# A change to a kernel

A Trainium2 kernel in Tile for eight cores. Each change is traced through the code before it is run; then its result is given, and at the end why.

## The inputs

From the reference program:

~~~python
D_MODEL = 2048
BATCH = 1
SEQ = 1024
DEPTH = 2
HEAD_DIM = 128
WIDTH_A = D_MODEL // 2
WIDTH_B = D_MODEL // 2
N_HEADS_A = WIDTH_A // HEAD_DIM
N_HEADS_B = WIDTH_B // HEAD_DIM
CHUNK = 128
Q_BLOCK = 128
SSM_WIDTH = D_MODEL // 2
SSM_GROUP = 16
SSM_GROUPS = SSM_WIDTH // SSM_GROUP
SSM_STATE = 64
EPS = 1e-6
DT_MIN = 1e-3
DT_MAX = 1e-1
kernel_name = "hybrid_sgu_stickbreak_s5_adaln"
_drawn_inputs = setup_float32
def setup_float32(seed: int = 0) -> dict:
    key = jax.random.key(0)
    ks = jax.random.split(key, 24)
    n_even = (DEPTH + 1) // 2
    n_odd = DEPTH // 2
    d = D_MODEL
    nrm = jax.random.normal
    w_in_ab_cols = 3 * WIDTH_A + 4 * WIDTH_B
    log_dt = jax.random.uniform(ks[20], (n_odd, SSM_GROUPS), minval=math.log(DT_MIN), maxval=math.log(DT_MAX))
    n_idx = jnp.arange(SSM_STATE, dtype=jnp.float32)
    return {
        "x": nrm(ks[0], (BATCH, SEQ, d)),
        "c": nrm(ks[1], (BATCH, d)),
        "ln_pre_g": 1.0 + 0.02 * nrm(ks[2], (DEPTH, d)),
        "ln_post_g": 1.0 + 0.02 * nrm(ks[3], (DEPTH, d)),
        "w_mod": nrm(ks[4], (DEPTH, d, 3 * d)) * d ** -0.5,
        "b_mod": 0.02 * nrm(ks[5], (DEPTH, 3 * d)),
        "w_in_ab": nrm(ks[6], (n_even, d, w_in_ab_cols)) * d ** -0.5,
        "w_out_ab": nrm(ks[7], (n_even, WIDTH_A + WIDTH_B, d)) * (WIDTH_A + WIDTH_B) ** -0.5,
        "sgu_norm_g": 1.0 + 0.02 * nrm(ks[8], (n_even, WIDTH_A)),
        "sgu_w": nrm(ks[9], (n_even, N_HEADS_A, CHUNK, CHUNK)) * CHUNK ** -0.5,
        "sgu_b": 1.0 + 0.02 * nrm(ks[10], (n_even, N_HEADS_A, CHUNK)),
        "w_in_ssm": nrm(ks[11], (n_odd, d, 2 * SSM_WIDTH)) * d ** -0.5,
        "w_out_ssm": nrm(ks[12], (n_odd, SSM_WIDTH, d)) * SSM_WIDTH ** -0.5,
        "lam_re": -0.5 + 0.01 * nrm(ks[13], (n_odd, SSM_GROUPS, SSM_STATE)),
        "lam_im": math.pi * n_idx + 0.01 * nrm(ks[14], (n_odd, SSM_GROUPS, SSM_STATE)),
        "b_re": nrm(ks[15], (n_odd, SSM_GROUPS, SSM_STATE, SSM_GROUP)) * (2 * SSM_GROUP) ** -0.5,
        "b_im": nrm(ks[16], (n_odd, SSM_GROUPS, SSM_STATE, SSM_GROUP)) * (2 * SSM_GROUP) ** -0.5,
        "c_re": nrm(ks[17], (n_odd, SSM_GROUPS, SSM_GROUP, SSM_STATE)) * (2 * SSM_STATE) ** -0.5,
        "c_im": nrm(ks[18], (n_odd, SSM_GROUPS, SSM_GROUP, SSM_STATE)) * (2 * SSM_STATE) ** -0.5,
        "d_skip": nrm(ks[19], (n_odd, SSM_WIDTH)),
        "log_dt": log_dt,
        "w_glu": nrm(ks[21], (n_odd, SSM_WIDTH, SSM_WIDTH)) * SSM_WIDTH ** -0.5,
        "b_glu": 0.02 * nrm(ks[22], (n_odd, SSM_WIDTH)),
    }
def setup_float32(seed=0):
    import zlib
    import numpy as np
    out = dict(_drawn_inputs(seed))
    spreads = {}
    factors = {'ln_pre_g': 2.723,
     'ln_post_g': 3.915,
     'sgu_norm_g': 144.712,
     'sgu_b': 86.394,
     'lam_re': 200.0,
     'b_glu': 8.0,
     'lam_im': 16.772,
     'b_re': 30.496,
     'b_im': 27.74,
     'c_re': 28.632,
     'c_im': 30.802,
     'log_dt': 21.604}
    for name, (base, spread) in spreads.items():
        noise = np.random.default_rng([zlib.crc32(name.encode()), seed]).standard_normal(out[name].shape)
        drawn = base * np.exp(spread * noise) if base else spread * noise
        out[name] = __import__('jax').numpy.asarray(drawn.astype(out[name].dtype))
    for name, factor in factors.items():
        out[name] = (out[name] * factor).astype(out[name].dtype)
    return out
def setup_inputs():
    return {k: jnp.asarray(v).astype(jnp.bfloat16) for k, v in setup_float32(0).items()}
~~~

## The kernel

This version passes the check below. Parts that the changes do not touch are left out, as marked.

~~~python
import math
import numpy as np
import ml_dtypes
import concourse.bass as bass
from concourse.libnrt import PhysicalAddress, get_dma_mask_from_physical, logical_to_physical_core_id
from concourse import mybir
BF = mybir.dt.bfloat16
F32 = mybir.dt.float32
A = mybir.AluOpType
AF = mybir.ActivationFunctionType
ds = bass.ds
GROUP = [list(range(8))]
EPS = 1e-6
TAP = None
OFF = {"gg1": 38.5, "yg": 30, "jr": 18, "yg2": 22, "junk": 26, "xn": 30, "xnT": 34, "fr": 0, "fk": 2.25, "sn": 4.5, "cs": 6.75, "mg": 9, "pwr": 9.25, "pwi": 9.5, "br_": 10.25, "bi_": 10.5, "tb": 10.75, "bb0": 11, "bb1": 11.5, "CT0": 12, "CT1": 12.5, "cm0": 13, "cm1": 14, "cm2": 15, "cm3": 16, "cn": 17, "bre": 17.5, "bim": 17.75, "WBn": 39.75, "qT": 0, "kT": 2, "vt": 4, "ga": 6, "gu": 6, "vh": 8, "sbz": 10, "mixa": 12, "mixb": 14, "sza": 16, "sg": 18, "keep": 19, "beta": 27, "Sx": 31, "w": 35.5, "wT": 37.5, "ra": 0, "rb": 2, "tt": 19, "dg": 21, "jk": 19, "jq": 16, "on_t": 22, "fs": 18, "xn1": 0, "h1": 4, "usend": 8, "urecv": 10, "sz": 12, "zsg": 14, "X": 16, "m4": 18, "n4": 18, "Xp": 22, "Gs": 26, "Hs": 28, "gsend": 30.5, "grecv": 32.5, "y2": 34.5, "gsz": 36.5, "sgl": 14, "jk2": 18}
W8 = ("core_a", "core_b", "hbm")
def input_shard_spec():
    s8 = (None, W8)
    return {
        "x": (None, W8, None),
        "sgu_norm_g": s8,
        "sgu_w": (None, W8, None, None),
# ... lines 23 to 32 left out
def _consts():
    i = np.arange(128)
    ident = np.eye(128)
    neg = np.where(i[None, :] >= i[:, None], -1e30, 0.0)
    tril = np.where(i[None, :] <= i[:, None], 1.0, 0.0)
    ints = np.broadcast_to(i[None, :], (128, 128))
    bd = np.where((i[:, None] // 64) == (np.arange(32)[None, :] // 16), 1.0, 0.0)
    return np.concatenate([ident, neg, tril, ints, bd], 1).astype(ml_dtypes.bfloat16)
def tap(nc, name, ap):
    if TAP is not None and name in TAP:
        d = nc.dram_tensor("tap_" + name, list(ap.shape), ap.dtype)
        nc.sync.dma_start(out=d[tuple(slice(None) for _ in ap.shape)], in_=ap)
def kernel(tc, ins, outs):
    nc = tc.nc
    PE, ACT, DVE, POOL, SP = nc.tensor, nc.scalar, nc.vector, nc.gpsimd, nc.sync
    out = outs[0]
    mm = PE.matmul
    cinl = nc.inline_tensor(_consts())
    KB = 1024
# ... lines 52 to 57 left out
    ):
        if True:
            def pst(shape=(128, 512), dt=F32):
                return ps.tile(list(shape), dt, name="ps", tag="ps")
            def bt(shape, off, name):
                return big.tile(shape, BF, name=name, offset=off)
            def ct(shape, dt, name):
                return cst.tile(shape, dt, name=name)
            def t1(shape, dt, name, bufs=1, o=None):
                return ph.tile(shape, dt, name=name, bufs=bufs, offset=int((OFF[name] if o is None else o) * KB))
            def fl(t):
                return t[:].rearrange("p a b -> p (a b)")
            def c2(t):
                return t.rearrange("p (R i) -> p R i", i=2)
# ... lines 72 to 77 left out
            rowA = ct([50, 128], BF, "rowA")
            rowL = ct([32, 128], BF, "rowL")
            rowB = ct([96, 128], BF, "rowB")
            ldt = ct([4, 2], BF, "ldt")
            ws = ct([128, 128], BF, "ws")
            wsT = ct([128, 128], BF, "wsT")
            brow = ct([128, 128], BF, "brow")
            bre = t1([128, 4, 16], BF, "bre")
            bim = t1([128, 4, 16], BF, "bim")
            cn = t1([128, 2, 2, 64], BF, "cn")
            def tiles_of(name):
                return ins[name][:, :].rearrange("l (k p) -> (l k) p", p=128)
            ACT.dma_start(out=rowC[:], in_=ins["c"][0].rearrange("(k p) -> k p", p=128))
            ACT.dma_start(out=cc_[:], in_=cinl[:, :])
# ... lines 92 to 94 left out
            small1 = [
                (rowA[0:32], tiles_of("ln_post_g")),
                (rowA[32:40], tiles_of("b_glu")),
                (rowA[40:41], ins["d_skip"][:, :]),
                (rowA[41:42], ins["sgu_norm_g"][:, :]),
                (rowA[42:46], ins["lam_re"][0].rearrange("(p g) n -> p (g n)", g=2)),
                (rowA[46:50], ins["lam_im"][0].rearrange("(p g) n -> p (g n)", g=2)),
            ]
            small2 = [
                (ldt[:], ins["log_dt"][0].rearrange("(p g) -> p g", g=2)),
                (ws[:], ins["sgu_w"][0, 0]),
                (cn[:, 0, 0, :], ins["c_re"][0].rearrange("g c n -> (g c) n")),
                (cn[:, 1, 0, :], ins["c_im"][0].rearrange("g c n -> (g c) n")),
            ]
            small3 = [
                (bre[:], ins["b_re"][0].rearrange("(p g) n c -> (g n) p c", g=2)),
                (bim[:], ins["b_im"][0].rearrange("(p g) n c -> (g n) p c", g=2)),
                (brow[:], ins["sgu_b"][0, 0].partition_broadcast(128)),
            ]
            ident, neg, tril = cc_[:, 0:128], cc_[:, 128:256], cc_[:, 256:384]
            ints, bdm = cc_[:, 384:512], cc_[:, 512:544]
            wm0 = bt([128, 16, 4, 128], 0, "wm0")
            wmsrc = [ins["w_mod"][l].rearrange("(k p) (s c) -> p k s c", p=128, s=3) for l in range(2)]
            for k4 in range(4):
                for sg in range(2):
                    SP.dma_start(
                        out=wm0[:, 4 * k4 : 4 * k4 + 4, 2 * sg : 2 * sg + 2, :].rearrange("p k i c -> p k (i c)"),
                        in_=wmsrc[0][:, 4 * k4 : 4 * k4 + 4, sg, ds(spid * 256, 256)],
                    )
            win = [bt([128, 4, 7, 128], 96 * KB + 7 * KB * q, f"win{q}") for q in range(4)]
            wsrc = ins["w_in_ab"][0].rearrange("(k p) (s c) -> p k s c", p=128, s=7)
            def load_win(q, segs):
                for s in segs:
                    SP.dma_start(out=win[q][:, :, s, :], in_=wsrc[:, 4 * q : 4 * q + 4, s, ds(spid * 128, 128)])
            def gate(ap):
                POOL.memset(ap, 0.0)
            nhalf = ct([128, 16], F32, "nhalf")
# ... lines 132 to 135 left out
            DVE.memset(ones[:], 1.0)
            def rstd_of(ss, n, name):
                w = ss.shape[1]
                ms = ct([128, w], F32, name + "_ms")
                r = ct([128, w], F32, name)
                DVE.tensor_scalar(ms[:], ss, 1.0 / n, EPS, A.mult, A.add)
                POOL.tensor_tensor(r[:], ms[:], nhalf[:, 0:w], A.pow)
                return r
            NP = [(0, 2), (2, 2), (4, 4), (8, 4), (12, 4)]
            hTt = [bt([128, 8, n, 128], 64 * KB + 2 * KB * k, f"hT{i}") for i, (k, n) in enumerate(NP)]
            def hv(kt):
                for i, (k, n) in enumerate(NP):
                    if k <= kt < k + n:
                        return hTt[i][:, :, kt - k, :]
# ... lines 150 to 165 left out
            for o_, i_ in small1 + small2:
                ACT.dma_start(out=o_, in_=i_)
            modg = ct([128, 8, 4], F32, "modg")
            pm = pst()
            def mod0(k0, k1):
                for kt in range(k0, k1):
                    for i in range(4):
                        mm(
                            pm[:, i : i + 1], wm0[:, kt, i, :], cond[:, kt : kt + 1],
                            start=(kt == 0 and i == 0), stop=(kt == 15), skip_group_check=True,
                        )
            mod0(0, 4)
            with tc.collective(replica_groups=GROUP, shared_outs=[h[:] for h in hTt] + [modg[:]], sems=6) as cc:
# ... lines 179 to 204 left out
                mod0(4, 16)
                mods = ct([128, 4], F32, "mods")
                DVE.tensor_copy(mods[:], pm[:, 0:4])
                KT = ct([128, 8, 128], BF, "KT")
# ... lines 209 to 211 left out
                def piece(q):
                    k, n = NP[q]
                    incs[q] = cc.remote_dma_broadcast_einops(
                        hTt[q][:].rearrange("p R k t -> p R (k t)"),
                        xnT[:, k : k + n, :].rearrange("p k t -> p (k t)"),
                        remote_sem=cc.sems[q], repeat="R p f -> S p R f",
                    )
                def wait(q):
                    cc.wait_inc(cc.sems[q], incs[q], acquire=[hTt[q][:]])
                def arrived(q):
                    POOL.tensor_copy(dum[0:1, q : q + 1], hTt[q][0:1, 0, 0, 0:1])
# ... lines 223 to 228 left out
                wait(0)
                cc.wait_inc(cc.sems[5], im, acquire=[modg[:]])
                arrived(0)
                piece(1)
# ... lines 233 to 246 left out
                wait(4)
                POOL.memset(KT[:], 0.0)
            for s in (6, 0, 2):
                for q in range(4):
# ... lines 251 to 258 left out
            WO = list(zip([8, 9, 10, 11, 12, 13, 14, 15, 0, 1, 2, 3, 4, 5, 6, 7],
                          [48, 52, 56, 60, 0, 4, 8, 12, 16, 20, 24, 28, 32, 36, 40, 44]))
            wout = {}
            for k, o in WO:
                wout[k] = bt([128, 2048], o * KB, f"wout{k}")
                SP.dma_start(out=wout[k][:], in_=ins["w_out_ab"][0, k * 128 : k * 128 + 128, :])
            tpa = pst((128, 1024), BF)
            PE.transpose(tpa[:, 0:50], rowA[0:50, :], ident[0:50, 0:50])
            DVE.tensor_copy(colA[:, 48:98], tpa[:, 0:50])
            DVE.tensor_tensor(ws[:], ws[:], tril, A.mult)
            tpw = pst((128, 1024), BF)
            PE.transpose(tpw[:, 0:128], ws[:], ident)
            DVE.tensor_copy(wsT[:], tpw[:, 0:128])
            dtc = ct([128, 4], F32, "dtc")
            ldx = ct([4, 2, 64], BF, "ldx")
            DVE.tensor_copy(ldx[:], ldt[:].unsqueeze(2).to_broadcast([4, 2, 64]))
            tpd = pst((128, 1024), BF)
            PE.transpose(tpd[:, 0:4], ldx[:].rearrange("p g n -> p (g n)"), ident[0:4, 0:4])
            DVE.tensor_copy(dtc[:], tpd[:, 0:4])
            ACT.activation(dtc[:], dtc[:], AF.Exp)
            for o_, i_ in small3:
                ACT.dma_start(out=o_, in_=i_)
            DVE.tensor_copy(cn[:, :, 1, :], cn[:, :, 0, :])
            CT = [ct([128, 4, 32], F32, f"CT{i}") for i in range(2)]
            for i in range(2):
                tpc = pst((128, 1024), BF)
                PE.transpose(tpc[:, 0:128], cn[:, i].rearrange("p a n -> p (a n)"), ident)
                DVE.tensor_tensor(
                    CT[i][:], tpc[:, 0:128].rearrange("p (q c) -> p q c", q=4),
                    bdm.unsqueeze(1).to_broadcast([128, 4, 32]), A.mult,
                )
# ... lines 290 to 294 left out
            def apply(k0, k1):
                for kt in range(k0, k1):
                    v = hv(kt)
                    DVE.tensor_scalar(v, v, G0[:, kt : kt + 1], sh0[:, kt : kt + 1], A.mult, A.add)
            CA = ct([128, 9, 2, 4, 32], BF, "CA")
# ... lines 300 to 322 left out
            def tables():
                lr, li = colA[:, 90:94], colA[:, 94:98]
                def s4(name, w=4):
                    return ct([128, w], F32, "s4" + name)
                lrdt, th, kk, rt, ft = s4("a"), s4("b"), s4("c"), s4("d"), s4("e")
                MAGIC = 12582912.0
                TWO_PI = 2.0 * math.pi
# ... lines 330 to 366 left out
                SC = TWO_PI * (1.0 - 3e-7)
# ... lines 368 to 395 left out
                def b16(t):
                    return t[:].unsqueeze(2).to_broadcast([128, 4, 16])
# ... lines 398 to 469 left out
            S_ = 1.0 / math.sqrt(128.0)
# ... lines 471 to 475 left out
            def silu_to(dst, p, nm):
                sg = t1([128, 512], BF, nm, 1 if nm == "sg" else 2)
                ACT.activation(sg[:], p[:], AF.Sigmoid)
                DVE.tensor_tensor(dst, p[:], sg[:], A.mult)
            def proj2(seg, hf, fin):
                p = pst()
                for kt in range(16):
                    mm(
                        p[:], win[kt // 4][:, kt % 4, seg, :], hv(kt)[:, 4 * hf : 4 * hf + 4, :],
                        start=(kt == 0), stop=(kt == 15),
                    )
                    if kt == 15:
                        fin(p)
                    if kt % 4 == 3:
                        yield
            def gelus(ps_):
                for hf in range(2):
                    ACT.activation(gu[:, 512 * hf : 512 * hf + 512], ps_[hf][:], AF.Gelu_apprx_tanh)
            def p2all():
                for hf in (1, 0):
                    yield from proj2(6, hf, lambda p, hf=hf: silu_to(sbz[:, 512 * hf : 512 * hf + 512], p, "sg"))
                au = []
                yield from proj2(0, 0, au.append)
                yield from proj2(0, 1, lambda p: gelus(au + [p]))
                for hf in range(2):
                    yield from proj2(2, hf, lambda p, hf=hf: silu_to(sza[:, 512 * hf : 512 * hf + 512], p, "sg"))
            p2 = p2all()
            def fill(n):
                for _ in range(n):
                    next(p2, None)
            st = {}
            def attn_z(i):
                L = (i + 1) * 128
                keep = t1([128, 1024], F32, "keep", 2)
                beta = t1([128, 1024], BF, "beta", 2)
                Sx = t1([128, 1026], BF, "Sx", 2)
                w = t1([128, 1024], BF, "w")
                st[i] = w
                for c0 in range(0, L, 512):
                    n = min(512, L - c0)
                    z = pst()
                    last = c0 + n == L
                    if last:
                        mm(z[:, n - 128 : n], ident, neg, start=True, stop=False, skip_group_check=True)
                    mm(z[:, 0:n], qT[:, i * 128 : i * 128 + 128], kT[:, c0 : c0 + n], start=not last, stop=True,
                       skip_group_check=True)
                    ACT.activation(keep[:, c0 : c0 + n], z[:, 0:n], AF.Sigmoid, scale=-S_)
                    ACT.activation(beta[:, c0 : c0 + n], z[:, 0:n], AF.Sigmoid, scale=S_)
                DVE.memset(Sx[:, L + 1 : L + 2], 1.0)
                DVE.tensor_tensor_scan(
                    Sx[:, 1 : L + 1][:, ::-1], keep[:, 0:L][:, ::-1], zero[:].to_broadcast([128, L]), 1.0, A.mult, A.add
                )
                DVE.tensor_tensor(w[:, 0:L], beta[:, 0:L], Sx[:, 2 : L + 2], A.mult)
            def attn_t(i):
                L = (i + 1) * 128
                w = st[i]
                wT = t1([128, 1024], BF, "wT")
                st[i] = wT
                tp = pst((128, 1024), BF)
                for kb in range(i + 1):
                    PE.transpose(tp[:, kb * 128 : kb * 128 + 128], w[:, kb * 128 : kb * 128 + 128], ident)
                ACT.copy(wT[:, 0:L], tp[:, 0:L])
            def attn_o(i):
                wT = st[i]
                o = pst()
                for kb in range(i + 1):
                    mm(o[:, 0:128], vt[:, kb, :], wT[:, kb * 128 : kb * 128 + 128], start=(kb == 0), stop=(kb == i))
                DVE.tensor_tensor(mixb[:, i, :], o[:, 0:128], sbz[:, i * 128 : i * 128 + 128], A.mult)
# ... lines 544 to 546 left out
            def sgu_a():
                for n in range(8):
                    jk = t1([128, 128], BF, "jk", 2)
                    DVE.scalar_tensor_tensor(
                        jk[:], ga[:, n, :], 1.0, ga[:, n, :], A.mult, A.mult, accum_out=ssv[:, n : n + 1]
                    )
                rsv = rstd_of(ssv[:], 128, "rsv")
                tts["r"] = rsv
            def sgu_b():
                rsv = tts["r"]
                for n in range(8):
                    DVE.tensor_scalar(vh[:, n, :], ga[:, n, :], rsv[:, n : n + 1], None, A.mult)
            def sgu_s(hf):
                s_ = pst()
                for j in range(4):
                    mm(s_[:, j * 128 : j * 128 + 128], vh[:, 4 * hf + j, :], wsT[:], start=(j == 0), stop=True,
                       skip_group_check=True)
                mv = mixa[:, 4 * hf : 4 * hf + 4, :]
                DVE.scalar_tensor_tensor(
                    mv, s_[:].rearrange("p (n t) -> p n t", n=4), colA[:, 89:90],
                    brow[:].unsqueeze(1).to_broadcast([128, 4, 128]), A.mult, A.add,
                )
            def mixa_mul(hf, t):
                mv = mixa[:, 4 * hf : 4 * hf + 4, :].rearrange("p n t -> p (n t)")
                DVE.tensor_tensor(mv, mv, t[:, 512 * hf : 512 * hf + 512], A.mult)
            modr = ct([128, 8], F32, "modr")
            modrg = ct([128, 8, 8], F32, "modrg")
            def mod_rest():
                pr = pst()
                for kt in range(16):
                    for i in range(8):
                        mm(
                            pr[:, i : i + 1], wmr[:, kt, i, :], cond[:, kt : kt + 1],
                            start=(kt == 0 and i == 0), stop=(kt == 15), skip_group_check=True,
                        )
                    if kt % 4 == 3:
                        yield
                DVE.tensor_copy(modr[:], pr[:, 0:8])
                with tc.collective(replica_groups=GROUP, shared_outs=[modrg[:]], sems=1) as cc:
                    ir = cc.remote_dma_broadcast_einops(
                        modrg[:], modr[:], remote_sem=cc.sems[0], repeat="R p f -> S p R f"
                    )
                    cc.wait_inc(cc.sems[0], ir, acquire=[modrg[:]])
            sgu_a()
            attn_z(7)
            attn_z(6)
            fill(6)
            sgu_b()
            mr = mod_rest()
            order = [7, 6, 5, 4, 3, 2, 1, 0]
            for n_, i in enumerate(order):
                attn_t(i)
                fill(1)
                attn_o(i)
                if n_ + 2 < 8:
                    attn_z(order[n_ + 2])
                if i in (6, 5, 4, 3):
                    next(mr)
                if i == 4:
                    sgu_s(0)
                    sgu_s(1)
                fill(1)
                if i == 3:
                    next(mr, None)
                if i == 1:
                    mixa_mul(0, gu)
                    mixa_mul(1, gu)
            for _ in p2:
                pass
            mixa_mul(0, sza)
            mixa_mul(1, sza)
            tap(nc, "mixb", mixb[:])
            tap(nc, "mixa", mixa[:])
            ra = t1([128, 8, 128], BF, "ra")
            rb = t1([128, 8, 128], BF, "rb")
            with tc.collective(replica_groups=GROUP, shared_outs=[rb[:], ra[:]], sems=2) as cc:
                ib = cc.remote_dma_broadcast_einops(rb[:], mixb[:], remote_sem=cc.sems[0], rearrange="R p S f -> S p R f")
                ia = cc.remote_dma_broadcast_einops(ra[:], mixa[:], remote_sem=cc.sems[1], rearrange="R p S f -> S p R f")
                cc.wait_inc(cc.sems[0], ib, acquire=[rb[:]])
                cc.wait_inc(cc.sems[1], ia, acquire=[ra[:]])
            wu = [bt([128, 1024], 64 * KB + 2 * KB * k, f"wu{k}") for k in range(16)]
            wz = [bt([128, 1024], 96 * KB + 2 * KB * k, f"wz{k}") for k in range(16)]
            gate(wu[0][0:1, 0:1])
            for k in range(16):
                SP.dma_start(out=wu[k][:], in_=ins["w_in_ssm"][0, k * 128 : k * 128 + 128, 0:1024])
            for k in range(16):
                SP.dma_start(out=wz[k][:], in_=ins["w_in_ssm"][0, k * 128 : k * 128 + 128, 1024:2048])
            gg = [ct([128, 2048], BF, "gg0"), t1([128, 2048], BF, "gg1")]
            sh1 = ct([128, 16], F32, "sh1")
# ... lines 636 to 638 left out
            DVE.tensor_tensor(G1[:], G1[:], colA[:, 32:48], A.mult)
            def gates(l, i0, b0):
                gc = ct([128, 16], F32, f"gc{l}")
                DVE.tensor_tensor(c2(gc[:]), modrg[:, :, i0 : i0 + 2], c2(colB[:, b0 : b0 + 16]), A.add)
                DVE.tensor_tensor(gc[:], gc[:], colA[:, 48 + 16 * l : 64 + 16 * l], A.mult)
                gch = ct([128, 16], BF, f"gch{l}")
                DVE.tensor_copy(gch[:], gc[:])
                for b4 in range(4):
                    pg = pst()
                    for j in range(4):
                        kt = 4 * b4 + j
                        mm(
                            pg[:, j * 128 : j * 128 + 128], gch[:, kt : kt + 1].to_broadcast([128, 128]), ident,
                            start=(j == 0), stop=True, skip_group_check=True,
                        )
                    ACT.copy(gg[l][:, 512 * b4 : 512 * b4 + 512], pg[:])
            yps = [pst() for _ in range(4)]
            WK = [k for k, o in WO]
            def lt0(k):
                return (ra if k < 8 else rb)[:, k % 8, :]
# ... lines 659 to 672 left out
            for b in range(4):
                c = slice(512 * b, 512 * b + 512)
                for n_, k in enumerate(WK[10:]):
                    mm(yps[b][:], lt0(k), wout[k][:, c], start=False, stop=(n_ == 5))
                jq = t1([128, 512], BF, "jq", 2)
                ACT.activation(jq[:], yps[b][:], AF.Square, accum_out=ssy[:, b : b + 1])
                DVE.tensor_tensor(yg[:, c], yps[b][:], gg[0][:, c], A.mult)
                jq = t1([128, 512], BF, "jq", 2)
                ACT.activation(jq[:], yg[:, c], AF.Square, accum_out=syy[:, b : b + 1])
                if b == 3:
                    sst = ct([128, 1], F32, "sst")
                    DVE.tensor_reduce(sst[:], ssy[:], mybir.AxisListType.X, A.add)
                    rsy0 = rstd_of(sst[:], 2048, "rsy0")
                jr = t1([128, 512], BF, "jr", 2)
                DVE.scalar_tensor_tensor(jr[:], yg[:, c], 2.0, x_sb[:, c], A.mult, A.mult, accum_out=sxy[:, b : b + 1])
# ... lines 688 to 696 left out
            h1 = t1([128, 16, 128], BF, "h1")
            pu = [pst() for _ in range(2)]
            gates(1, 6, 80)
            WB = ct([128, 8, 2, 128], BF, "WB")
            for h in range(2):
                tpx = pst((128, 1024), BF)
                for j in range(8):
                    PE.transpose(tpx[:, j * 128 : j * 128 + 128], WBn[:, 4 * h + j // 2, j % 2, :], ident)
                (DVE.tensor_copy if h else ACT.copy)(WB[:, 4 * h : 4 * h + 4].rearrange("p s i n -> p (s i n)"), tpx[:])
            def x1_chunk(b):
                c = slice(512 * b, 512 * b + 512)
                DVE.scalar_tensor_tensor(x1[:, c], yg[:, c], rsy0[:, 0:1], x_sb[:, c], A.mult, A.add)
                DVE.tensor_scalar(xn1[:, c], x1[:, c], rs1[:, 0:1], None, A.mult)
            tpy = {}
            def h1_t(b):
                tpy[b] = pst((128, 1024), BF)
                for j in range(4):
                    kt = 4 * b + j
                    PE.transpose(tpy[b][:, j * 128 : j * 128 + 128], xn1[:, kt * 128 : kt * 128 + 128], ident)
# ... lines 716 to 728 left out
            def u_chunk(b):
                for kt in range(4 * b, 4 * b + 4):
                    for m in range(8):
                        mm(
                            pu[m // 4][:, (m % 4) * 128 : (m % 4) * 128 + 128], wu[kt][:, m * 128 : m * 128 + 128],
                            h1[:, kt, :], start=(kt == 0 and m % 4 == 0), stop=(kt == 15), skip_group_check=True,
                        )
# ... lines 736 to 761 left out
            with tc.collective(replica_groups=GROUP, shared_outs=[urecv[:]], sems=1) as cc:
# ... lines 763 to 765 left out
                )
                cc.wait_inc(cc.sems[0], iu, acquire=[urecv[:]])
            wglu = bt([128, 8, 1024], 48 * KB, "wglu")
            wos = [bt([128, 2048], 4 * KB * k, f"wos{k}") for k in range(8)]
# ... lines 770 to 777 left out
            def zproj():
                for mp in range(2):
                    pz.append(pst())
                    for mj in range(4):
                        m = 4 * mp + mj
                        for kt in range(16):
                            mm(
                                pz[mp][:, mj * 128 : mj * 128 + 128], wz[kt][:, m * 128 : m * 128 + 128], h1[:, kt, :],
                                start=(kt == 0 and mj == 0), stop=(kt == 15), skip_group_check=True,
                            )
                        yield
            pk = pst()
            for p in range(4):
                for i in range(2):
                    mm(
                        pk[32 * p : 32 * p + 32, 0:256], bbh[i][:, p].rearrange("p g c -> p (g c)"), CA[:, 0:8, i, p, :],
                        start=(i == 0), stop=(i == 1), tile_position=(0, 32 * p), skip_group_check=True,
                    )
            for p in range(4):
                DVE.tensor_copy(
                    KT[32 * p : 32 * p + 32, :, 32 * p : 32 * p + 32],
                    pk[32 * p : 32 * p + 32, 0:256].rearrange("p (t c) -> p t c", t=8),
                )
            DVE.scalar_tensor_tensor(KT[:, 0, :], ident, colA[:, 88:89], KT[:, 0, :], A.mult, A.add)
            zp = zproj()
            next(zp)
            next(zp)
            next(zp)
            px = [pst() for _ in range(4)]
# ... lines 807 to 814 left out
            X = [t1([128, 4, 128], BF, f"X{i}", o=16 + i) for i in range(2)]
# ... lines 816 to 818 left out
            for _ in zp:
                pass
            zsg = []
            for mp in range(2):
# ... lines 823 to 827 left out
            Hs = t1([128, 2, 4, 130], BF, "Hs")
            POOL.memset(Hs[:, :, :, 0:1], 0.0)
            DVE.tensor_tensor(fl(m4[0]), fl(X[0]), fl(cosT), A.mult)
            DVE.tensor_tensor(fl(m4[1]), fl(X[1]), fl(sinT), A.mult)
# ... lines 832 to 864 left out
            def ca(i, b):
                for s in range(4 * b, 4 * b + 4):
                    for p in range(4):
                        mm(
                            py[b][32 * p : 32 * p + 32, (s % 4) * 128 : (s % 4) * 128 + 128],
                            CA[:, s + 1, i, p, :], Hs[:, i, p, 0:128],
                            start=False, stop=(i == 1), tile_position=(0, 32 * p), skip_group_check=True,
                        )
# ... lines 873 to 882 left out
            with tc.collective(replica_groups=GROUP, shared_outs=[grecv[:]], sems=1) as cc:
                ig = cc.remote_dma_broadcast_einops(
                    grecv[:], gsend[:], remote_sem=cc.sems[0], rearrange="R p S f -> S p R f"
                )
                cc.wait_inc(cc.sems[0], ig, acquire=[grecv[:]])
            gate(wos[3][0:1, 0:1])
            for k in range(3, 8):
                SP.dma_start(out=wos[k][:], in_=ins["w_out_ssm"][0, k * 128 : k * 128 + 128, :])
            fin = [bt([128, 8, 512], 64 * KB + 8 * KB * b, f"fin{b}") for b in range(4)]
            with tc.collective(replica_groups=GROUP, shared_outs=[f[:] for f in fin], sems=4) as cc:
# ... lines 893 to 912 left out
                for b in range(4):
# ... lines 914 to 916 left out
                    jq = t1([128, 512], BF, "jq", 2)
                    ACT.activation(jq[:], yp2[b][:], AF.Square, accum_out=ss2[:, b : b + 1])
                    DVE.tensor_tensor(yg2[:, c], yp2[b][:], gg[1][:, c], A.mult)
                sst2 = ct([128, 1], F32, "sst2")
                DVE.tensor_reduce(sst2[:], ss2[:], mybir.AxisListType.X, A.add)
                rsy1 = rstd_of(sst2[:], 2048, "rsy1")
                for b in range(4):
                    c = slice(512 * b, 512 * b + 512)
                    DVE.scalar_tensor_tensor(fs[b][:], yg2[:, c], rsy1[:, 0:1], x1[:, c], A.mult, A.add)
                def store(b, r0, r1, src):
                    SP.dma_start(
                        out=out[0, r0 * 128 : r1 * 128, 512 * b : 512 * b + 512].rearrange("(R p) f -> p R f", p=128),
                        in_=src,
                    )
                for arm in tc.SwitchCoreId([mybir.EngineType.Pool, mybir.EngineType.SP], n=128):
# ... lines 932 to 934 left out
                    if arm.logical % 8 == 0:
                        cc.wait_entry_barrier(synchronizes=[f[:] for f in fin])
                        total = sum(bin(m).count("1") for m in masks)
                        for b in range(4):
                            cc.wait_inc(cc.sems[b], total, acquire=[fin[b][:]])
                        for b in range(4):
                            store(b, 0, 1, fs[b][:].unsqueeze(1))
                            store(b, 1, 8, fin[b][:, 1:8, :])
                    else:
                        r = arm.logical % 8
                        to = PhysicalAddress.from_phys(phys[0])
# ... lines 946 to 951 left out
~~~

## The check

Each version is built for the chip and then run in the instruction-level simulator with its race detector on. The run must end, and the outputs must be finite and agree with the reference within bounds. A version can fail by a data race, a semaphore race, a deadlock, NaN or inf, wrong values, a read of memory that it has not written, or a refusal by the build. The simulator fills memory that was never written with NaN and refuses most reads of bytes that still belong to an earlier tile. Tile gives a tile its slot at its first write; tiles of one tag take their slots in the order in which the code first writes them, while other ready work may be reordered; a deadlock over slots is found when the kernel is built. The race detector takes semaphore waits and drains, with what follows from them, as order. Queue order serves between TensorE's matmuls and transposes, except in the row-tile case below; on another engine it does not order a compute instruction's write after an earlier compute instruction's read, whatever the distance. It also counts as data races, when nothing orders them, two engines on one PSUM bank and 32-partition quadrant, reads included; two matmuls from different row tiles of one tiling mode into one bank and quadrant; and two Pool instructions in which different Q7 cores both read or both write the same 16 partitions, the cores being counted from each operand's start partition. A wait on an engine's compute instruction covers its earlier compute instructions. Most reads of SBUF or PSUM bytes last written under another tensor's name are refused, padding included.

## Change 1, to the kernel above

~~~diff
--- before.py
+++ after.py
@@ -75,16 +75,15 @@
             spid = SP.partition_id()
             cc_ = ct([128, 544], BF, "consts")
             rowC = ct([16, 128], BF, "rowC")
-            rowA = ct([50, 128], BF, "rowA")
+            rowA = ct([42, 128], BF, "rowA")
             rowL = ct([32, 128], BF, "rowL")
             rowB = ct([96, 128], BF, "rowB")
-            ldt = ct([4, 2], BF, "ldt")
             ws = ct([128, 128], BF, "ws")
             wsT = ct([128, 128], BF, "wsT")
             brow = ct([128, 128], BF, "brow")
             bre = t1([128, 4, 16], BF, "bre")
             bim = t1([128, 4, 16], BF, "bim")
-            cn = t1([128, 2, 2, 64], BF, "cn")
+            cn = ct([128, 2, 2, 64], BF, "cn")
             def tiles_of(name):
                 return ins[name][:, :].rearrange("l (k p) -> (l k) p", p=128)
             ACT.dma_start(out=rowC[:], in_=ins["c"][0].rearrange("(k p) -> k p", p=128))
@@ -92,34 +91,38 @@
             nc.scalar.preload_act_table(AF.Sigmoid)
             ACT.dma_start(out=rowB[:], in_=tiles_of("b_mod"))
             ACT.dma_start(out=rowL[:], in_=tiles_of("ln_pre_g"))
+            lamr = ct([128, 4], BF, "lamr")
+            lami = ct([128, 4], BF, "lami")
+            ldt = ct([128, 4], BF, "ldt")
+            def cols(ap):
+                return ap.rearrange("(p g) n -> (g n) p", g=2)
             small1 = [
+                (lamr[:], cols(ins["lam_re"][0])),
+                (lami[:], cols(ins["lam_im"][0])),
+                (ldt[0:64], ins["log_dt"][0].rearrange("(p g) -> g p", g=2)[0].partition_broadcast(64)),
+                (ldt[64:128], ins["log_dt"][0].rearrange("(p g) -> g p", g=2)[1].partition_broadcast(64)),
+            ]
+            small2 = [
+                (bre[:], ins["b_re"][0].rearrange("(p g) n c -> (g n) p c", g=2)),
+                (bim[:], ins["b_im"][0].rearrange("(p g) n c -> (g n) p c", g=2)),
                 (rowA[0:32], tiles_of("ln_post_g")),
                 (rowA[32:40], tiles_of("b_glu")),
                 (rowA[40:41], ins["d_skip"][:, :]),
                 (rowA[41:42], ins["sgu_norm_g"][:, :]),
-                (rowA[42:46], ins["lam_re"][0].rearrange("(p g) n -> p (g n)", g=2)),
-                (rowA[46:50], ins["lam_im"][0].rearrange("(p g) n -> p (g n)", g=2)),
-            ]
-            small2 = [
-                (ldt[:], ins["log_dt"][0].rearrange("(p g) -> p g", g=2)),
                 (ws[:], ins["sgu_w"][0, 0]),
+                (brow[:], ins["sgu_b"][0, 0].partition_broadcast(128)),
                 (cn[:, 0, 0, :], ins["c_re"][0].rearrange("g c n -> (g c) n")),
                 (cn[:, 1, 0, :], ins["c_im"][0].rearrange("g c n -> (g c) n")),
-            ]
-            small3 = [
-                (bre[:], ins["b_re"][0].rearrange("(p g) n c -> (g n) p c", g=2)),
-                (bim[:], ins["b_im"][0].rearrange("(p g) n c -> (g n) p c", g=2)),
-                (brow[:], ins["sgu_b"][0, 0].partition_broadcast(128)),
             ]
             ident, neg, tril = cc_[:, 0:128], cc_[:, 128:256], cc_[:, 256:384]
             ints, bdm = cc_[:, 384:512], cc_[:, 512:544]
             wm0 = bt([128, 16, 4, 128], 0, "wm0")
             wmsrc = [ins["w_mod"][l].rearrange("(k p) (s c) -> p k s c", p=128, s=3) for l in range(2)]
-            for k4 in range(4):
+            for k8 in range(2):
                 for sg in range(2):
                     SP.dma_start(
-                        out=wm0[:, 4 * k4 : 4 * k4 + 4, 2 * sg : 2 * sg + 2, :].rearrange("p k i c -> p k (i c)"),
-                        in_=wmsrc[0][:, 4 * k4 : 4 * k4 + 4, sg, ds(spid * 256, 256)],
+                        out=wm0[:, 8 * k8 : 8 * k8 + 8, 2 * sg : 2 * sg + 2, :].rearrange("p k i c -> p k (i c)"),
+                        in_=wmsrc[0][:, 8 * k8 : 8 * k8 + 8, sg, ds(spid * 256, 256)],
                     )
             win = [bt([128, 4, 7, 128], 96 * KB + 7 * KB * q, f"win{q}") for q in range(4)]
             wsrc = ins["w_in_ab"][0].rearrange("(k p) (s c) -> p k s c", p=128, s=7)
@@ -163,8 +166,8 @@
             PE.transpose(tpc0[:, 0:16], rowC[:], ident[0:16, 0:16])
             ACT.activation(csg[:], tpc0[:, 0:16], AF.Sigmoid)
             DVE.tensor_tensor(cond[:], csg[:], tpc0[:, 0:16], A.mult)
-            for o_, i_ in small1 + small2:
-                ACT.dma_start(out=o_, in_=i_)
+            for o_, i_ in small1:
+                ACT.dma_start(out=o_, in_=i_, allow_slow_non_contiguous=True)
             modg = ct([128, 8, 4], F32, "modg")
             pm = pst()
             def mod0(k0, k1):
@@ -174,7 +177,6 @@
                             pm[:, i : i + 1], wm0[:, kt, i, :], cond[:, kt : kt + 1],
                             start=(kt == 0 and i == 0), stop=(kt == 15), skip_group_check=True,
                         )
-            mod0(0, 4)
             with tc.collective(replica_groups=GROUP, shared_outs=[h[:] for h in hTt] + [modg[:]], sems=6) as cc:
                 ss0t = ct([128, 1], F32, "ss0t")
                 DVE.tensor_tensor(ss0t[:], ss0[:, 0:1], ss0[:, 1:2], A.add)
@@ -202,7 +204,7 @@
                 P1 = ct([128, 16], F32, "P1")
                 DVE.tensor_scalar(P0[:], colB[:, 16:32], 1.0, None, A.add)
                 DVE.tensor_scalar(P1[:], colB[:, 64:80], 1.0, None, A.add)
-                mod0(4, 16)
+                mod0(0, 16)
                 mods = ct([128, 4], F32, "mods")
                 DVE.tensor_copy(mods[:], pm[:, 0:4])
                 KT = ct([128, 8, 128], BF, "KT")
@@ -246,6 +248,8 @@
                 load_win(3, (3, 4, 1, 5))
                 wait(4)
                 POOL.memset(KT[:], 0.0)
+                POOL.tensor_copy(cn[:, :, 1, :], cn[:, :, 0, :])
+                POOL.tensor_tensor(ws[:], ws[:], tril, A.mult)
             for s in (6, 0, 2):
                 for q in range(4):
                     load_win(q, (s,))
@@ -262,31 +266,11 @@
             for k, o in WO:
                 wout[k] = bt([128, 2048], o * KB, f"wout{k}")
                 SP.dma_start(out=wout[k][:], in_=ins["w_out_ab"][0, k * 128 : k * 128 + 128, :])
-            tpa = pst((128, 1024), BF)
-            PE.transpose(tpa[:, 0:50], rowA[0:50, :], ident[0:50, 0:50])
-            DVE.tensor_copy(colA[:, 48:98], tpa[:, 0:50])
-            DVE.tensor_tensor(ws[:], ws[:], tril, A.mult)
-            tpw = pst((128, 1024), BF)
-            PE.transpose(tpw[:, 0:128], ws[:], ident)
-            DVE.tensor_copy(wsT[:], tpw[:, 0:128])
+            for o_, i_ in small2:
+                ACT.dma_start(out=o_, in_=i_)
             dtc = ct([128, 4], F32, "dtc")
-            ldx = ct([4, 2, 64], BF, "ldx")
-            DVE.tensor_copy(ldx[:], ldt[:].unsqueeze(2).to_broadcast([4, 2, 64]))
-            tpd = pst((128, 1024), BF)
-            PE.transpose(tpd[:, 0:4], ldx[:].rearrange("p g n -> p (g n)"), ident[0:4, 0:4])
-            DVE.tensor_copy(dtc[:], tpd[:, 0:4])
-            ACT.activation(dtc[:], dtc[:], AF.Exp)
-            for o_, i_ in small3:
-                ACT.dma_start(out=o_, in_=i_)
-            DVE.tensor_copy(cn[:, :, 1, :], cn[:, :, 0, :])
+            ACT.activation(dtc[:], ldt[:], AF.Exp)
             CT = [ct([128, 4, 32], F32, f"CT{i}") for i in range(2)]
-            for i in range(2):
-                tpc = pst((128, 1024), BF)
-                PE.transpose(tpc[:, 0:128], cn[:, i].rearrange("p a n -> p (a n)"), ident)
-                DVE.tensor_tensor(
-                    CT[i][:], tpc[:, 0:128].rearrange("p (q c) -> p q c", q=4),
-                    bdm.unsqueeze(1).to_broadcast([128, 4, 32]), A.mult,
-                )
             sh0 = ct([128, 16], F32, "sh0")
             G0 = ct([128, 16], F32, "G0")
             DVE.tensor_tensor(c2(sh0[:]), modg[:, :, 0:2], c2(colB[:, 0:16]), A.add)
@@ -321,7 +305,7 @@
                 else:
                     DVE.tensor_tensor(dst[1], c0[:], c1[:], A.add)
             def tables():
-                lr, li = colA[:, 90:94], colA[:, 94:98]
+                lr, li = lamr[:], lami[:]
                 def s4(name, w=4):
                     return ct([128, w], F32, "s4" + name)
                 lrdt, th, kk, rt, ft = s4("a"), s4("b"), s4("c"), s4("d"), s4("e")
@@ -590,47 +574,67 @@
             sgu_a()
             attn_z(7)
             attn_z(6)
-            fill(6)
+            fill(4)
+            mr = mod_rest()
+            next(mr)
+            fill(1)
+            next(mr)
+            fill(1)
             sgu_b()
-            mr = mod_rest()
+            tpa = pst((128, 1024), BF)
+            PE.transpose(tpa[:, 0:42], rowA[:], ident[0:42, 0:42])
+            PE.transpose(tpa[:, 128:256], ws[:], ident)
+            for i in range(2):
+                PE.transpose(tpa[:, 256 + 128 * i : 384 + 128 * i], cn[:, i].rearrange("p a n -> p (a n)"), ident)
+            DVE.tensor_copy(colA[:, 48:90], tpa[:, 0:42])
+            DVE.tensor_copy(wsT[:], tpa[:, 128:256])
+            for i in range(2):
+                DVE.tensor_tensor(
+                    CT[i][:], tpa[:, 256 + 128 * i : 384 + 128 * i].rearrange("p (q c) -> p q c", q=4),
+                    bdm.unsqueeze(1).to_broadcast([128, 4, 32]), A.mult,
+                )
             order = [7, 6, 5, 4, 3, 2, 1, 0]
-            for n_, i in enumerate(order):
+            def block(n_, i):
                 attn_t(i)
                 fill(1)
                 attn_o(i)
                 if n_ + 2 < 8:
                     attn_z(order[n_ + 2])
-                if i in (6, 5, 4, 3):
+                if i in (7, 6):
                     next(mr)
                 if i == 4:
                     sgu_s(0)
                     sgu_s(1)
                 fill(1)
-                if i == 3:
+                if i == 6:
                     next(mr, None)
                 if i == 1:
                     mixa_mul(0, gu)
                     mixa_mul(1, gu)
-            for _ in p2:
-                pass
-            mixa_mul(0, sza)
-            mixa_mul(1, sza)
-            tap(nc, "mixb", mixb[:])
-            tap(nc, "mixa", mixa[:])
+            for n_ in range(6):
+                block(n_, order[n_])
+            wu = [bt([128, 1024], 64 * KB + 2 * KB * k, f"wu{k}") for k in range(16)]
+            wz = [bt([128, 1024], 96 * KB + 2 * KB * k, f"wz{k}") for k in range(16)]
             ra = t1([128, 8, 128], BF, "ra")
             rb = t1([128, 8, 128], BF, "rb")
             with tc.collective(replica_groups=GROUP, shared_outs=[rb[:], ra[:]], sems=2) as cc:
+                for n_ in range(6, 8):
+                    block(n_, order[n_])
                 ib = cc.remote_dma_broadcast_einops(rb[:], mixb[:], remote_sem=cc.sems[0], rearrange="R p S f -> S p R f")
+                cc.wait_inc(cc.sems[0], ib, acquire=[rb[:]])
+                for _ in p2:
+                    pass
+                mixa_mul(0, sza)
+                mixa_mul(1, sza)
                 ia = cc.remote_dma_broadcast_einops(ra[:], mixa[:], remote_sem=cc.sems[1], rearrange="R p S f -> S p R f")
-                cc.wait_inc(cc.sems[0], ib, acquire=[rb[:]])
                 cc.wait_inc(cc.sems[1], ia, acquire=[ra[:]])
-            wu = [bt([128, 1024], 64 * KB + 2 * KB * k, f"wu{k}") for k in range(16)]
-            wz = [bt([128, 1024], 96 * KB + 2 * KB * k, f"wz{k}") for k in range(16)]
             gate(wu[0][0:1, 0:1])
             for k in range(16):
                 SP.dma_start(out=wu[k][:], in_=ins["w_in_ssm"][0, k * 128 : k * 128 + 128, 0:1024])
             for k in range(16):
                 SP.dma_start(out=wz[k][:], in_=ins["w_in_ssm"][0, k * 128 : k * 128 + 128, 1024:2048])
+            tap(nc, "mixb", mixb[:])
+            tap(nc, "mixa", mixa[:])
             gg = [ct([128, 2048], BF, "gg0"), t1([128, 2048], BF, "gg1")]
             sh1 = ct([128, 16], F32, "sh1")
             G1 = ct([128, 16], F32, "G1")
@@ -670,21 +674,36 @@
             syy = ct([128, 4], F32, "syy")
             yg = t1([128, 2048], F32, "yg")
             x1 = ct([128, 2048], BF, "x1")
+            def sq_y(b):
+                jq = t1([128, 512], BF, "jq", 2)
+                ACT.activation(jq[:], yps[b][:], AF.Square, accum_out=ssy[:, b : b + 1])
+            def sq_yg(b):
+                jq = t1([128, 512], BF, "jq", 2)
+                ACT.activation(jq[:], yg[:, 512 * b : 512 * b + 512], AF.Square, accum_out=syy[:, b : b + 1])
+            def mul_yg(b):
+                c = slice(512 * b, 512 * b + 512)
+                DVE.tensor_tensor(yg[:, c], yps[b][:], gg[0][:, c], A.mult)
+            def dot_xy(b):
+                c = slice(512 * b, 512 * b + 512)
+                jr = t1([128, 512], BF, "jr", 2)
+                DVE.scalar_tensor_tensor(jr[:], yg[:, c], 2.0, x_sb[:, c], A.mult, A.mult, accum_out=sxy[:, b : b + 1])
             for b in range(4):
                 c = slice(512 * b, 512 * b + 512)
                 for n_, k in enumerate(WK[10:]):
                     mm(yps[b][:], lt0(k), wout[k][:, c], start=False, stop=(n_ == 5))
-                jq = t1([128, 512], BF, "jq", 2)
-                ACT.activation(jq[:], yps[b][:], AF.Square, accum_out=ssy[:, b : b + 1])
-                DVE.tensor_tensor(yg[:, c], yps[b][:], gg[0][:, c], A.mult)
-                jq = t1([128, 512], BF, "jq", 2)
-                ACT.activation(jq[:], yg[:, c], AF.Square, accum_out=syy[:, b : b + 1])
-                if b == 3:
-                    sst = ct([128, 1], F32, "sst")
-                    DVE.tensor_reduce(sst[:], ssy[:], mybir.AxisListType.X, A.add)
-                    rsy0 = rstd_of(sst[:], 2048, "rsy0")
-                jr = t1([128, 512], BF, "jr", 2)
-                DVE.scalar_tensor_tensor(jr[:], yg[:, c], 2.0, x_sb[:, c], A.mult, A.mult, accum_out=sxy[:, b : b + 1])
+                sq_y(b)
+                if b < 3:
+                    mul_yg(b)
+                    dot_xy(b)
+                if 0 < b < 3:
+                    sq_yg(b - 1)
+            sst = ct([128, 1], F32, "sst")
+            DVE.tensor_reduce(sst[:], ssy[:], mybir.AxisListType.X, A.add)
+            rsy0 = rstd_of(sst[:], 2048, "rsy0")
+            mul_yg(3)
+            sq_yg(2)
+            sq_yg(3)
+            dot_xy(3)
             sxyt = ct([128, 1], F32, "sxyt")
             syyt = ct([128, 1], F32, "syyt")
             ss1 = ct([128, 1], F32, "ss1")
@@ -696,13 +715,6 @@
             xn1 = t1([128, 2048], BF, "xn1")
             h1 = t1([128, 16, 128], BF, "h1")
             pu = [pst() for _ in range(2)]
-            gates(1, 6, 80)
-            WB = ct([128, 8, 2, 128], BF, "WB")
-            for h in range(2):
-                tpx = pst((128, 1024), BF)
-                for j in range(8):
-                    PE.transpose(tpx[:, j * 128 : j * 128 + 128], WBn[:, 4 * h + j // 2, j % 2, :], ident)
-                (DVE.tensor_copy if h else ACT.copy)(WB[:, 4 * h : 4 * h + 4].rearrange("p s i n -> p (s i n)"), tpx[:])
             def x1_chunk(b):
                 c = slice(512 * b, 512 * b + 512)
                 DVE.scalar_tensor_tensor(x1[:, c], yg[:, c], rsy0[:, 0:1], x_sb[:, c], A.mult, A.add)
@@ -786,21 +798,13 @@
                                 start=(kt == 0 and mj == 0), stop=(kt == 15), skip_group_check=True,
                             )
                         yield
-            pk = pst()
-            for p in range(4):
-                for i in range(2):
-                    mm(
-                        pk[32 * p : 32 * p + 32, 0:256], bbh[i][:, p].rearrange("p g c -> p (g c)"), CA[:, 0:8, i, p, :],
-                        start=(i == 0), stop=(i == 1), tile_position=(0, 32 * p), skip_group_check=True,
-                    )
-            for p in range(4):
-                DVE.tensor_copy(
-                    KT[32 * p : 32 * p + 32, :, 32 * p : 32 * p + 32],
-                    pk[32 * p : 32 * p + 32, 0:256].rearrange("p (t c) -> p t c", t=8),
-                )
-            DVE.scalar_tensor_tensor(KT[:, 0, :], ident, colA[:, 88:89], KT[:, 0, :], A.mult, A.add)
+            WB = ct([128, 8, 2, 128], BF, "WB")
+            for h in range(2):
+                tpx = pst((128, 1024), BF)
+                for j in range(8):
+                    PE.transpose(tpx[:, j * 128 : j * 128 + 128], WBn[:, 4 * h + j // 2, j % 2, :], ident)
+                (DVE.tensor_copy if h else ACT.copy)(WB[:, 4 * h : 4 * h + 4].rearrange("p s i n -> p (s i n)"), tpx[:])
             zp = zproj()
-            next(zp)
             next(zp)
             next(zp)
             px = [pst() for _ in range(4)]
@@ -816,6 +820,16 @@
             for p in range(4):
                 ACT.copy(X[0][:, p], px[p][:, 0:128])
                 DVE.tensor_copy(X[1][:, p], px[p][:, 128:256])
+            pk = pst()
+            for p in range(4):
+                for i in range(2):
+                    mm(
+                        pk[32 * p : 32 * p + 32, 0:256], bbh[i][:, p].rearrange("p g c -> p (g c)"), CA[:, 0:8, i, p, :],
+                        start=(i == 0), stop=(i == 1), tile_position=(0, 32 * p), skip_group_check=True,
+                    )
+            for _ in range(3):
+                next(zp)
+            gates(1, 6, 80)
             for _ in zp:
                 pass
             zsg = []
@@ -827,6 +841,12 @@
             Gs = [t1([128, 4, 128], BF, f"Gs{i}", o=26 + i) for i in range(2)]
             Hs = t1([128, 2, 4, 130], BF, "Hs")
             POOL.memset(Hs[:, :, :, 0:1], 0.0)
+            for p in range(4):
+                ACT.copy(
+                    KT[32 * p : 32 * p + 32, :, 32 * p : 32 * p + 32],
+                    pk[32 * p : 32 * p + 32, 0:256].rearrange("p (t c) -> p t c", t=8),
+                )
+            DVE.scalar_tensor_tensor(KT[:, 0, :], ident, colA[:, 88:89], KT[:, 0, :], A.mult, A.add)
             DVE.tensor_tensor(fl(m4[0]), fl(X[0]), fl(cosT), A.mult)
             DVE.tensor_tensor(fl(m4[1]), fl(X[1]), fl(sinT), A.mult)
             DVE.tensor_tensor(fl(Xp[0]), fl(m4[0]), fl(m4[1]), A.add)
@@ -916,10 +936,12 @@
                         mm(yp2[b][:], y2[:, kt, :], wos[kt][:, c], start=False, stop=(kt == 7))
                     jq = t1([128, 512], BF, "jq", 2)
                     ACT.activation(jq[:], yp2[b][:], AF.Square, accum_out=ss2[:, b : b + 1])
-                    DVE.tensor_tensor(yg2[:, c], yp2[b][:], gg[1][:, c], A.mult)
+                    if b < 3:
+                        DVE.tensor_tensor(yg2[:, c], yp2[b][:], gg[1][:, c], A.mult)
                 sst2 = ct([128, 1], F32, "sst2")
                 DVE.tensor_reduce(sst2[:], ss2[:], mybir.AxisListType.X, A.add)
                 rsy1 = rstd_of(sst2[:], 2048, "rsy1")
+                DVE.tensor_tensor(yg2[:, 1536:2048], yp2[3][:], gg[1][:, 1536:2048], A.mult)
                 for b in range(4):
                     c = slice(512 * b, 512 * b + 512)
                     DVE.scalar_tensor_tensor(fs[b][:], yg2[:, c], rsy1[:, 0:1], x1[:, c], A.mult, A.add)
@@ -939,6 +961,7 @@
                             cc.wait_inc(cc.sems[b], total, acquire=[fin[b][:]])
                         for b in range(4):
                             store(b, 0, 1, fs[b][:].unsqueeze(1))
+                        for b in range(4):
                             store(b, 1, 8, fin[b][:, 1:8, :])
                     else:
                         r = arm.logical % 8
~~~

### Trace

**Step 1. The diff in order.**
- Tiles: `rowA` 50 to 42 rows; `cn` from `t1` to `ct`; `lamr`, `lami`, `ldt` become [128, 4] tiles.
- Lists: `small1` holds lam and `ldt`; `small2` now holds `bre`, `bim`, `rowA`, `ws`, `brow`, `cn`; `small3` goes.
- `wm0` loads: two blocks of 8 k instead of four of 4.
- The loop `small1 + small2` becomes `small1` only; `mod0(0, 4)` joins `mod0(0, 16)`.
- After `wait(4)`: Pool ops on `cn` and `ws`.
- After the `wout` loads: the `small2` loop; `tpa`, `tpw`, `tpd`, `tpc` removed; `dtc` comes from `ldt`.
- `tables()` reads `lamr`, `lami`.
- Attention: `mod_rest` starts earlier, one `tpa` bank takes four transposes, and `block` is a function whose last two calls run inside the ra/rb collective.
- The y reduction is split into helpers; `gates(1, …)`, `WB` and `pk` move; `KT` copies go to ACT.
- Tail: the `yg2` product for b=3 and the store order.

**Step 2. `lamr`, `lami`, `ldt` loads.** `cols` turns (8, 64) into (g n) p: g steps 64 and n steps 1, so 128 partitions merge and p steps 128, count 4. `ldt[0:64]` takes groups 0, 2, 4, 6 and `ldt[64:128]` takes 1, 3, 5, 7. Together all 128×4 elements are written. `ACT.activation(dtc[:], ldt[:], AF.Exp)` follows the DMAs in the code, so Tile orders it. The layout matches the old columns of `colA`, where row p held (g n). This place closes.

**Step 3. `wm0` and `mod0`.** k8=0 covers kt 0 to 7 and k8=1 covers 8 to 15; sg 0 and 1 cover i 0..1 and 2..3. All 64 slices are written before `mod0(0, 16)`. `start` is set only at kt=0, i=0, and later columns find cleared bits and overwrite, as the Trainium skill states on its PSUM page. `mods` is copied after kt=15. Closed.

**Step 4. Who writes `cn` and `ws` before the Pool ops?** The new lines inside the first collective are
`POOL.tensor_copy(cn[:, :, 1, :], cn[:, :, 0, :])` and `POOL.tensor_tensor(ws[:], ws[:], tril, A.mult)`.
The bytes of `cn[:, 0, 0, :]`, `cn[:, 1, 0, :]` and `ws[:]` come only from entries of `small2`. Before the change, `for o_, i_ in small1 + small2: ACT.dma_start(out=o_, in_=i_)` stood ahead of the collective. That loop is now `for o_, i_ in small1:`, and `small1` holds `lamr`, `lami` and two halves of `ldt`, nothing else.

**Step 5. Where does `small2` run now?** The added loop `for o_, i_ in small2: ACT.dma_start(out=o_, in_=i_)` stands after `SP.dma_start(out=wout[k][:], …)`, hence after the collective block and after the `for s in (6, 0, 2)` loop. In code order: Pool reads `cn[:, :, 0, :]`, Pool reads `ws`, then, later, the DMAs that fill them.

Could Tile move the DMA ahead? Tile tracks dependencies in the order of the trace: the DMA to `ws` writes bytes that Pool has read and written, so it is ordered after Pool (write after read, write after write). The same holds for `cn[:, :, 0, :]`. The order is fixed the wrong way on every schedule.

Could an unprinted line load them? `small2` is defined with these entries by the diff itself, and its only printed loop is the late one; lines left out around the collective are unchanged, and the old code loaded these tiles in the removed loop. No printed line writes either tile earlier.

**Step 6. What the read meets.** `ws` is [128, 128] bf16 and `cn` is [128, 2, 2, 64] bf16, both from `cst`, where the printed tiles are given their own bytes without an `offset`. The Pool instruction reads 256 B per partition of `ws` and two runs of 128 B per partition of `cn`, with no earlier write under those names. In the simulator this is NaN-filled memory, or some other tile's bytes if the slot was reused. Both are reads of unwritten data. `tril` itself is loaded early by `cc_`, so it is not at fault.

**Step 7. What would follow.** The later DMA overwrites `ws` with the unmasked matrix, so `wsT` would lack the causal mask, giving wrong values in `sgu_s`. `cn[:, :, 1, :]` is not rewritten by the DMA, so NaN would stay there and reach `CT` through the transpose. These come after the read.

**Step 8. `mod_rest` count.** It yields at kt=3, 7, 11, 15. The calls are two before `sgu_b`, one at i=7, one at i=6, then `next(mr, None)` at i=6 runs the collective. The five resumptions match.

**Step 9. `p2` count.** Six `proj2` calls yield 24. Fills: 4+1+1 and 2 per block over 8 blocks, 22, and `for _ in p2` drains the rest before `mixa_mul(0, sza)`. `gu` is complete after 16 yields, well before i=1. Closed.

**Step 10. The `tpa` bank.** Transposes fill columns 0:42, 128:256, 256:384 and 384:512 of one 1024-element bf16 bank. The Trainium skill says that 2-byte transposes never accumulate and overwrite; these runs are even and start on 4-byte boundaries. The PSUM readers are DVE alone. `sgu_s` at i=4 reads `wsT` and `colA[:, 89:90]` after it. Closed apart from step 4's data.

**Step 11. PSUM tags later.** With `pz` 2, `pk` 1 and `px` 4 there are 7 tiles; `px` is evacuated to `X` before `gates(1, …)` asks for `pg`. `pk` is held until the ACT copies, which precede the `KT` scale. `KT` partition slices start at 32p on both operands. The exact `bufs` line is left out, so no deadlock is claimed.

**Step 12. Tail.** `yg2` for b=3 is written before the `fs` loop reads it, and splitting the stores changes only their order. `sq_yg(0)` and `sq_yg(1)` run at b=1 and 2, and 2 and 3 afterwards, so `syy` is complete. Closed.

**Step 13. Weighing.** The certain fault is in steps 4 to 6: Pool consumes `cn` and `ws` ahead of the loop that loads them, on every schedule. NaN and unmasked `wsT` are consequences. The forecast is a read of never-written memory.

Verdict before the run: it reads memory that it has not written, or goes out of bounds (chance of passing: 3 in 100).

### Result

The version read memory that it had not written, or went out of bounds.

~~~text
concourse.bass_interp.WorkerFailure: Worker process crashed during simulation: 2 (exit code 1), 4 (exit code 1), 5 (exit code 1), 6 (exit code 1), 7 (exit code 1)
Worker 2 raised RuntimeError: Attempt to read data for sbuf tensor cn_124 (id: 17) accessed memory that's uninitialized
(The other workers' errors are in this exception's `raised`, and on stderr.)
~~~

## Trying a fix

Steps 4 to 6 found this fault. The message's `cn_124` is the `cn` tile that worker 2 found uninitialized: the Pool copy reads `cn[:, :, 0, :]` before the `small2` loop loads it. The `ws` product has the same slip. Both must follow that loop and precede the `tpa` transposes.

~~~diff
--- before.py
+++ after.py
@@ -249,6 +249,4 @@
                 wait(4)
                 POOL.memset(KT[:], 0.0)
-                POOL.tensor_copy(cn[:, :, 1, :], cn[:, :, 0, :])
-                POOL.tensor_tensor(ws[:], ws[:], tril, A.mult)
             for s in (6, 0, 2):
                 for q in range(4):
@@ -269,4 +267,6 @@
             for o_, i_ in small2:
                 ACT.dma_start(out=o_, in_=i_)
+            POOL.tensor_copy(cn[:, :, 1, :], cn[:, :, 0, :])
+            POOL.tensor_tensor(ws[:], ws[:], tril, A.mult)
             dtc = ct([128, 4], F32, "dtc")
             ACT.activation(dtc[:], ldt[:], AF.Exp)
~~~

Both Pool operations now read what the `small2` DMAs wrote, and Tile makes them wait for it. They still precede the transposes of `cn` and `ws` into `tpa`, and all their operands start at partition 0. No tile or space is added. The main risk is a second fault behind the first: `CT` is now written during attention, and a left-out line might read it earlier. The moved PSUM tiles are a smaller risk, so a pass is more likely than not. Chance of passing: 68 in 100.

The patched version passed the check.

The pass confirms that placing both Pool operations after the `small2` loop closes the fault, though the patched version was not run on a chip. The patch cures it. It gives up only the early place of the two operations inside the first collective. The forecast's worry about an earlier reader of `CT` guessed at left-out lines, and the pass does not bear it out. The `ws` move was not tested alone.

## Why change 1 failed

The rule is the check's: most reads of memory never written are refused, the Pool copy's among them. Tile takes its dependencies from the code order, so a load that stands after its reader becomes a later writer. Before change 1, the `cn` copy and the `ws` multiply ran on DVE after the loop over `small1 + small2`, which protected both.

Not run on a chip, but the code settles harm there: stale bytes would stay in `cn[:, :, 1, :]` and reach `CT`, and the later DMA would leave `ws` unmasked.

The trace in hindsight. Steps 4 and 5 decided it: they list what `small1` still holds, place the `small2` loop after the collective, and note that Tile fixes the order in that direction. Step 6 gives the unwritten read.

The recounts of steps 8 and 9 hold: five resumptions of `mr`, and 24 yields against 22 fills. The `ws` read of step 6 is not named by the message, but it has the same cause, and the patched version moves it too. That version passed with the changes of steps 2, 3 and 8 to 12 in place, `tpa` and the PSUM tags included. Step 11 left the slot count open because the `bufs` line is left out; the pass shows no deadlock there.

To carry over. When a change splits or moves a loop of loads, go through each tile in the moved list and check that its first reader still stands after the DMA in code order, above all when the same change also moves that reader.
